# A change to a kernel

A Trainium2 kernel in Tile. Each change is traced through the code before it is run; then its result is given, and at the end why.

## The inputs

From the reference program:

~~~python
D_MODEL = 1024
BATCH = 1
SEQ = 256
DEPTH = 2
GRID_W = 64
CTX_LEN = 256
HEAD_DIM = 64
A_HEADS = 6
A_KV_HEADS = 2
WINDOW = 128
B_HEADS = 4
NA_ROWS = 8
NA_COLS = 16
C_HEADS = 6
C_KV_HEADS = 2
MIX_WIDTH = (A_HEADS + B_HEADS + C_HEADS) * HEAD_DIM
Q_BLOCK = 128
ROPE_BASE = 10000.0
N_EXPERTS = 16
N_EXPERT_GROUPS = 4
TOP_K = 2
D_EXPERT = 512
EXPERT_BLOCK = 512
N_MOD = 6
LN_EPS = 1e-6
QK_EPS = 1e-6
NEG_INF = -1e30
DEEPNORM_ALPHA = (2 * DEPTH) ** 0.25
DEEPNORM_BETA = (8 * DEPTH) ** -0.25
PROJ_SIZES = (A_HEADS * HEAD_DIM, A_KV_HEADS * HEAD_DIM, A_KV_HEADS * HEAD_DIM,
              B_HEADS * HEAD_DIM, B_HEADS * HEAD_DIM, B_HEADS * HEAD_DIM,
              C_HEADS * HEAD_DIM, C_KV_HEADS * HEAD_DIM, C_KV_HEADS * HEAD_DIM)
PROJ_WIDTH = sum(PROJ_SIZES)
VALUE_SLOTS = (2, 5, 8)
kernel_name = 'hybrid_dit_parallel_heads_grouped_moe'
_drawn_inputs = setup_inputs
def setup_inputs(seed: int = 0) -> dict:
    key = jax.random.key(seed)
    ks = jax.random.split(key, 21)
    nrm = jax.random.normal
    f32 = jnp.float32
    col_scale = np.concatenate([np.full((s,), DEEPNORM_BETA if i in VALUE_SLOTS else 1.0, np.float32)
                                for i, s in enumerate(PROJ_SIZES)])
    return {
        'x': nrm(ks[0], (BATCH, SEQ, D_MODEL), f32),
        'c': nrm(ks[1], (BATCH, D_MODEL), f32),
        'ctx': nrm(ks[2], (BATCH, CTX_LEN, D_MODEL), f32),
        'c_ctx': nrm(ks[3], (D_MODEL,), f32),
        'w_in': nrm(ks[4], (DEPTH, D_MODEL, PROJ_WIDTH), f32) * (D_MODEL ** -0.5) * jnp.asarray(col_scale),
        'w_out': nrm(ks[5], (DEPTH, MIX_WIDTH, D_MODEL), f32) * (MIX_WIDTH ** -0.5 * DEEPNORM_BETA),
        'sink': 0.5 * nrm(ks[6], (DEPTH, A_HEADS), f32),
        'rpb': 0.1 * nrm(ks[7], (DEPTH, B_HEADS, 2 * NA_ROWS - 1, 2 * NA_COLS - 1), f32),
        'q_gain': 1.0 + 0.05 * nrm(ks[8], (DEPTH, HEAD_DIM), f32),
        'k_gain': 1.0 + 0.05 * nrm(ks[9], (DEPTH, HEAD_DIM), f32),
        'w_ada': nrm(ks[10], (DEPTH, D_MODEL, N_MOD * D_MODEL), f32) * (0.1 * D_MODEL ** -0.5),
        'b_ada': 0.01 * nrm(ks[11], (DEPTH, N_MOD * D_MODEL), f32),
        'ln1_g': 1.0 + 0.05 * nrm(ks[12], (DEPTH, D_MODEL), f32),
        'ln1_b': 0.01 * nrm(ks[13], (DEPTH, D_MODEL), f32),
        'ln2_g': 1.0 + 0.05 * nrm(ks[14], (DEPTH, D_MODEL), f32),
        'ln2_b': 0.01 * nrm(ks[15], (DEPTH, D_MODEL), f32),
        'w_router': nrm(ks[16], (D_MODEL, N_EXPERTS), f32) * (D_MODEL ** -0.5),
        'router_bias': 0.01 * nrm(ks[17], (N_EXPERTS,), f32),
        'w1': nrm(ks[18], (DEPTH, N_EXPERTS, D_MODEL, D_EXPERT), f32) * (D_MODEL ** -0.5),
        'w3': nrm(ks[19], (DEPTH, N_EXPERTS, D_MODEL, D_EXPERT), f32) * (D_MODEL ** -0.5),
        'w2': nrm(ks[20], (DEPTH, N_EXPERTS, D_EXPERT, D_MODEL), f32) * (D_EXPERT ** -0.5 * DEEPNORM_BETA),
    }
def setup_inputs(seed=0):
    import zlib
    import numpy as np
    out = dict(_drawn_inputs(seed))
    spreads = {}
    factors = {'sink': 38.277, 'rpb': 22.873, 'q_gain': 8.0, 'k_gain': 5.395}
    for name, (base, spread) in spreads.items():
        noise = np.random.default_rng([zlib.crc32(name.encode()), seed]).standard_normal(out[name].shape)
        drawn = base * np.exp(spread * noise) if base else spread * noise
        out[name] = jnp.asarray(drawn.astype(out[name].dtype))
    for name, factor in factors.items():
        out[name] = (out[name] * factor).astype(out[name].dtype)
    return out
~~~

## The kernel

This version passes the check below. Parts that the changes do not touch are left out, as marked.

~~~python
from contextlib import ExitStack
import numpy as np
import concourse.bass as bass
import concourse.tile as tile
from concourse import mybir
from concourse._compat import with_exitstack
F32 = mybir.dt.float32
F32R = mybir.dt.float32r
BF16 = mybir.dt.bfloat16
I32 = mybir.dt.int32
U32 = mybir.dt.uint32
AF = mybir.ActivationFunctionType
ALU = mybir.AluOpType
AX = mybir.AxisListType
PSUM = bass.MemoryType.PSUM
DRAM = bass.MemoryType.DRAM
P = 128
D = 1024
KT = 8
L = 2
NT_LAT = 2
GRID_W = 64
N_TOK = 512
HD = 64
NE = 16
DE = 512
CAP = (96, 60)
ALPHA = float((2 * L) ** 0.25)
EPS = 1e-6
NEG = -1e30
RPB_W = 127
BIG_TOK = 16384.0
RING_A = 3
ADA_EARLY = 2
RING_U = 4
RING_B = 4
XS_UNIT = 1
DEPTH = 4
PACE = (10, 11)
G_SPLITS = 4
MOE_G = (20,)
WARM = (0, 20, 5, 4, 12, 0)
A_ORDER = (0, 3, 1, 4, 2, 5)
CONSTS = {}
_off = 0
for _n, _w in (("ident", 128), ("bmask", 64), ("sel", 2), ("cosx", 128), ("sinx", 128), ("iota", 128),               ("ig", 4), ("ie", 16), ("aux", 5), ("tri", 128), ("maskA", 256), ("ones", 128), ("big", 8)):
    if _n == "tri":
        N_KEEP = _off
    CONSTS[_n] = (_off, _w)
    _off += _w
N_CONST = _off
def const_blob():
# ... lines 53 to 60 left out
    m1 = np.where(i[None, :] >= i[:, None], 0.0, NEG)
    put("maskA", np.concatenate([m0, m1], 1))
# ... lines 63 to 73 left out
    c[0, CONSTS["big"][0]] = BIG_TOK
    put("aux", np.concatenate([i[:, None], np.broadcast_to(P * np.arange(4) - BIG_TOK, (P, 4))], 1))
# ... lines 76 to 80 left out
def layers(ctx: ExitStack, tc: tile.TileContext, x_in, x_ctx, c_in, w_in, w_out, w_ada, rows_in, lnv, sink, gains, rpbp,
           w_router, rbias, w1, w3, w2, consts, ln2c, bcol_in, out, dbg=None):
    nc = tc.nc
    V, S, G, T = nc.vector, nc.scalar, nc.gpsimd, nc.tensor
    def dump(name, ap):
        if dbg is not None and name in dbg:
            nc.sync.dma_start(dbg[name], ap)
    cpool = ctx.enter_context(tc.tile_pool(name="const", bufs=1))
    xpool = ctx.enter_context(tc.tile_pool(name="xs", bufs=1))
    ring = ctx.enter_context(tc.tile_pool(name="ring", bufs=RING_A))
    ringu = ctx.enter_context(tc.tile_pool(name="ringu", bufs=RING_U))
    wsp = ctx.enter_context(tc.tile_pool(name="wsp", bufs=3))
    sm = ctx.enter_context(tc.tile_pool(name="sm", bufs=6))
    dpool = ctx.enter_context(tc.tile_pool(name="dram", bufs=1, space=DRAM))
    cst = cpool.tile([P, N_KEEP], F32, name="cst")
    cT = cpool.tile([P, KT, 2], F32, name="cT")
    S.dma_start(cT, c_in)
    xs = xpool.tile([P, 4, D], F32, name="xs")
# ... lines 99 to 107 left out
    c2 = ringu.tile([P, 2048], F32, tag="wu", name="c2")[:, :N_CONST - N_KEEP]
    S.dma_start(c2, consts[:, N_KEEP:])
# ... lines 110 to 116 left out
    trib, onesb, big = cb("tri"), cb("ones"), cb("big")
# ... lines 118 to 121 left out
    G.tensor_scalar(out=nsink, in0=sinkb, scalar1=-1.0, scalar2=None, op0=ALU.mult)
# ... lines 123 to 136 left out
    S.activation(out=csil[:, :, 0:2], in_=cT, func=AF.Silu)
# ... lines 138 to 141 left out
    keep = {}
    def unit(src, pool=ring, tag="w"):
        t = pool.tile([P, 2048], F32, tag=tag, name="w")
        keep["unit"] = nc.sync.dma_start(t, src)
        return t
    def order(a, b, kind):
        tc.add_manual_dep(a.ins, b.ins.name, mybir.DependencyInfo(kind, mybir.DependencyReason.DATA), reason="order")
    zb = zeros.bitcast(BF16)
    def warm(n, bank, after=None):
        for _ in range(n):
            m = T.matmul(bank[:, 256:512], zb[:, :P], zb, start=True, stop=True)
            if after is not None:
                order(m, after, mybir.DependencyClass.NoSync)
            keep["warm"] = m
    def split_w(w, n=1024, eng=V, pair=None):
# ... lines 157 to 159 left out
        c = S.copy(h, w)
        d = eng.tensor_tensor(out=lo, in0=w, in1=h.bitcast(F32), op=ALU.subtract)
        if "head" in keep:
            first = keep["head"]
            order(c, first.pop(0) if len(first) > 1 else first[0], mybir.DependencyClass.NoSync)
        if "index" in keep and eng is V:
            order(d, keep["index"], mybir.DependencyClass.NoSync)
        return h, lo
    def mm3(out_, ah, al, bh, bl, start, stop):
        T.matmul(out_, ah, bh, start=start, stop=False)
        T.matmul(out_, ah, bl, start=False, stop=False)
        keep["product"] = T.matmul(out_, al, bh, start=False, stop=stop)
    def rsqrt(v, n):
        yi = sm.tile([P, n], I32, tag="rs_i", bufs=2, name="yi")
        V.tensor_scalar(out=yi, in0=v.bitcast(I32), scalar1=1, scalar2=None, op0=ALU.logical_shift_right)
        y = sm.tile([P, n], F32, tag="rs_y", bufs=2, name="y")
        V.tensor_scalar(out=y.bitcast(I32), in0=yi, scalar1=-1.0, scalar2=float(0x5F3759DF), op0=ALU.mult,
                        op1=ALU.add)
        for _ in range(3):
            a = sm.tile([P, n], F32, tag="rs_a", bufs=2, name="a")
            V.tensor_tensor(out=a, in0=y, in1=y, op=ALU.mult)
            b = sm.tile([P, n], F32, tag="rs_b", bufs=2, name="b")
            V.scalar_tensor_tensor(out=b, in0=a, scalar=-0.5, in1=v, op0=ALU.mult, op1=ALU.mult)
            y2 = sm.tile([P, n], F32, tag="rs_y", bufs=2, name="y2")
# ... lines 184 to 186 left out
    def stats(r, after=()):
        st = sm.tile([P, 2, 6], F32, tag="bnst", name="st")
        for j in range(2):
            d = V.bn_stats(out=st[:, j], in_=r[j])
            for a in after:
                order(d, a, mybir.DependencyClass.NoSync)
        mv = sm.tile([P, 2], F32, tag="bnmv", name="mv")
        V.bn_aggr(out=mv, in_=st)
        sd = sm.tile([P, 1], F32, tag="sd", name="sd")
        keep["root"] = S.activation(out=sd, in_=mv[:, 1:2], func=AF.Sqrt, bias=epsc)
        ve = sm.tile([P, 1], F32, tag="ve", name="ve")
        keep["moments"] = V.tensor_scalar(out=ve, in0=mv[:, 1:2], scalar1=EPS, scalar2=None, op0=ALU.add)
        def rstd():
            y = sm.tile([P, 1], F32, tag="ny", name="y")
            V.reciprocal(y, sd)
            a = sm.tile([P, 1], F32, tag="na", name="a")
# ... lines 203 to 205 left out
            nmr = sm.tile([P, 1], F32, tag="nmr", name="nmr")
# ... lines 207 to 219 left out
    def mod_row(l, v, r):
        return modd[l][v].rearrange("(g r) c -> r g c", r=32)[r].partition_broadcast(P)
# ... lines 222 to 230 left out
        acc = ps.tile([P, 512], F32, tag=tag, name="adat")
# ... lines 232 to 239 left out
    def ada(l, v, ps, tag):
# ... lines 241 to 266 left out
        elif v == 4:
# ... lines 268 to 270 left out
            sums = sm.tile([P, 2, 2, NE], F32, tag="rsum", name="sums", bufs=1)
# ... lines 272 to 283 left out
    ysum = [dpool.tile([n * P, D], F32, name=f"ysum{l}") for l, n in enumerate((4, 2))]
# ... lines 285 to 313 left out
        for _ in steps:
# ... lines 315 to 318 left out
        V.tensor_tensor(out=t, in0=sc, in1=lncol[:, 1][:, None, :].to_broadcast([P, 2, KT]), op=ALU.mult)
        V.tensor_tensor(out=sh, in0=sh, in1=t, op=ALU.add)
        V.tensor_tensor(out=sc, in0=sc, in1=lncol[:, 0][:, None, :].to_broadcast([P, 2, KT]), op=ALU.mult)
    def pre_moe(l, sb, sr):
# ... lines 323 to 325 left out
        with ExitStack() as st, ExitStack() as su:
            with ExitStack() as sa:
# ... lines 328 to 436 left out
                u_hl = [[ringu.tile([P, 2048], F32, tag="wu", name="u").bitcast(F32R).rearrange("p (k c) -> p k c", k=KT)
                         for _ in range(2)] for r in range(2)]
                with ExitStack() as sp:
# ... lines 440 to 445 left out
                    if l == 0:
                        early = [ap_.tile([P, 5120], F32, tag=tag, name="early") for tag in ("qkAB", "qkC")]
                        early = [t[:, u * 2048:u * 2048 + 2048] for t in early for u in range(2)]
                        def place(src):
                            if not early:
                                return unit(src)
                            t = early.pop(0)
                            nc.sync.dma_start(t, src)
                            return t
# ... lines 455 to 489 left out
                        t2 = wp.tile([P, 512], F32, tag="wb", name="t2")
# ... lines 491 to 499 left out
                    def finish(grp, t, src, lo, rs=None):
# ... lines 501 to 506 left out
                        if grp == "A" and t < 2:
                            src = rope(src, t, 0, 8, cosx[:, t], sinx[:, t])
                        elif grp == "C":
                            for h0, h1, i in ((0, 6, 0), (6, 8, 2)):
# ... lines 511 to 513 left out
                                dst = src[:, h0 * HD:h1 * HD].rearrange("p (h d) -> p h d", d=HD)
# ... lines 515 to 581 left out
                                sq = wp.tile([P, 512], F32, tag="wb", name="sq")
# ... lines 583 to 623 left out
                with ExitStack() as sp:
# ... lines 625 to 627 left out
                    o_hl = [ringu.tile([P, 2048], F32, tag="wu", name="o").bitcast(F32R).rearrange(
                        "p (x k c) -> p x k c", x=2, k=KT) for _ in range(n_out)]
# ... lines 630 to 650 left out
                    for t in range(n_out):
                        for a in range(0, KT, 4):
# ... lines 653 to 656 left out
                            oh = o_hl[t][:, 0, a:a + 4]
# ... lines 658 to 667 left out
            rt = sr.enter_context(tc.tile_pool(name="rt", bufs=1, side="right"))
            bcp = st.enter_context(tc.tile_pool(name="bc", bufs=1, side="right"))
            tmp = st.enter_context(tc.tile_pool(name="tmp", bufs=2, side="right"))
            ringb = sb.enter_context(tc.tile_pool(name="ringb", bufs=RING_B))
# ... lines 672 to 692 left out
                hl = ringb.tile([P, 2048], F32, tag="wb", name="hl") if kt in early else wos.tile(
                    [P, 2048], F32, tag=f"hl{kt}", name="hl")
# ... lines 695 to 699 left out
            def product(t, n, kt, acc):
# ... lines 701 to 703 left out
            def residual(t, n, z, acc):
                V.tensor_tensor(out=z[:, half[n]], in0=acc, in1=mods[t // 2][0][:, half[n]], op=ALU.mult)
                V.scalar_tensor_tensor(out=z[:, half[n]], in0=xs[:, t, half[n]], scalar=ALPHA, in1=z[:, half[n]],
                                       op0=ALU.mult, op1=ALU.add)
            def post_norm(t, z):
                _, gg, bb = mods[t // 2]
                mean, rstd = stats([z[:, h] for h in half])
                u2 = tmp.tile([P, D], F32, tag="u2", name="u2")
                if t < n_out - 1:
# ... lines 713 to 721 left out
                    S.activation(out=xs[:, t], in_=z, func=AF.Identity, scale=y, bias=nmr)
                else:
                    y, nmr = rstd()
                    order(S.activation(out=sm.tile([P, 1], F32, tag="sd", name="sigmoid"), in_=epsc, func=AF.Sigmoid),
                          keep["root"], mybir.DependencyClass.NoSync)
                    S.activation(out=xs[:, t], in_=z, func=AF.Identity, scale=y, bias=nmr)
                    order(G.tensor_tensor(out=u2, in0=xs[:, t], in1=gg, op=ALU.mult), keep["normed"],
# ... lines 729 to 732 left out
                keep["late"] = eng.tensor_tensor(out=xs[:, t], in0=xs[:, t], in1=lg, op=ALU.mult)
                keep["normed"] = eng.tensor_tensor(out=xs[:, t], in0=xs[:, t], in1=lb, op=ALU.add)
                S.dma_start(ysum[l][t * P:(t + 1) * P], xs[:, t])
                return z, mean, y
            def router(t, z, mean, y):
                r = t // 2
                for hf in range(2):
                    tp = pt2.tile([P, 512], F32, tag="tp", name="ztp")
                    for k in range(4):
                        kt = hf * 4 + k
                        T.transpose(tp[:, k * P:(k + 1) * P], z[:, kt * P:(kt + 1) * P], ident)
                    zt = tmp.tile([P, 512], F32, tag="zt", name="zt")
                    S.copy(zt, tp)
                    for k in range(4):
                        kt = hf * 4 + k
                        keep["logits"] = T.matmul(lgt[:, t * NE:(t + 1) * NE], zt[:, k * P:(k + 1) * P], wsc[:, r, kt],
                                                  start=(kt == 0), stop=(kt == 7))
                lo = aff[:, t]
                ms = sm.tile([P, NE], F32, tag="ms", name="ms", bufs=2)
# ... lines 752 to 755 left out
            for t in range(n_out):
                acc = [pp.tile([P, 512], F32, tag="acc", name="oacc") for n in range(2)]
                z = tmp.tile([P, D], F32, tag="z", name="z")
                if t == 0:
                    for kt in range(KT):
                        ws.append(w_half(kt))
                        for n in range(2):
                            product(t, n, kt, acc[n])
# ... lines 764 to 783 left out
            warm(WARM[0], lgt, keep["product"])
            router(*before)
            S.activation(out=aff, in_=aff, func=AF.Sigmoid)
            dump(f"x1_{l}", xs)
            dump(f"aff{l}", aff)
        return ringb, rt, u2d, aff
    def route(l, aff, nt, mp, ps):
        cap = CAP[l]
# ... lines 792 to 794 left out
        gs, g2 = tt("gs", [P, nt, 8]), tt("g2", [P, nt, 4])
        G.memset(gs, 4 * NEG)
        V.tensor_tensor(out=sel, in0=aff, in1=rbb[:, None, :].to_broadcast(sh), op=ALU.add)
        s4 = sel.rearrange("p t (g e) -> p (t g) e", e=4)
        hi, lo = tt("hi", [P, nt * 4, 2]), tt("lo", [P, nt * 4, 2])
        V.tensor_tensor(out=hi, in0=s4[:, :, 0::2], in1=s4[:, :, 1::2], op=ALU.max)
        V.tensor_tensor(out=lo, in0=s4[:, :, 0::2], in1=s4[:, :, 1::2], op=ALU.min)
        g2f = g2.rearrange("p t g -> p (t g)")
        h1 = tt("h1", [P, nt * 4])
        V.tensor_tensor(out=h1, in0=hi[:, :, 0], in1=hi[:, :, 1], op=ALU.min)
        V.tensor_tensor(out=g2f, in0=lo[:, :, 0], in1=lo[:, :, 1], op=ALU.max)
        V.tensor_tensor(out=hi[:, :, 0], in0=hi[:, :, 0], in1=hi[:, :, 1], op=ALU.max)
        V.tensor_tensor(out=g2f, in0=g2f, in1=h1, op=ALU.max)
        V.tensor_tensor(out=gs[:, :, 0:4], in0=hi[:, :, 0].rearrange("p (t g) -> p t g", g=4), in1=g2, op=ALU.add)
        def top(src, key):
            m8, i8 = tt(f"m8{key}", [P, nt, 8]), tt(f"i8{key}", [P, nt, 8], U32)
            for t in range(nt):
                V.max(out=m8[:, t], in_=src[:, t])
            for t in range(nt):
                V.max_index(out=i8[:, t], in_max=m8[:, t], in_values=src[:, t])
# ... lines 815 to 817 left out
        gi = top(gs, "g")
        off = tt("off", [P, nt, 4])
        V.tensor_tensor(out=off, in0=cc("ig")[:, None, :].to_broadcast([P, nt, 4]),
                        in1=gi[:, :, 0:1].to_broadcast([P, nt, 4]), op=ALU.not_equal)
        V.scalar_tensor_tensor(out=s4, in0=off.rearrange("p t g -> p (t g)").unsqueeze(2).to_broadcast([P, nt * 4, 4]),
                               scalar=NEG, in1=s4, op0=ALU.mult, op1=ALU.add)
        ei = top(sel, "e")
        ohs = []
        for k in range(2):
            oh = tt(f"oh{k}")
            V.tensor_tensor(out=oh, in0=cc("ie")[:, None, :].to_broadcast(sh), in1=ei[:, :, k:k + 1].to_broadcast(sh),
                            op=ALU.is_equal)
            ohs.append(oh)
        nr = nt // 2
        aux = tt("auxg", [P, nt, NE, 2 + 3 * nr], BF16)
        if nr > 1:
            G.memset(aux, 0.0)
        ic = cc("aux")
        G.tensor_copy(aux[:, :, :, 0], ic[:, 0:1].unsqueeze(2).to_broadcast(sh))
        G.tensor_copy(aux[:, :, :, 1], ic[:, 1:1 + nt].unsqueeze(2).to_broadcast(sh))
        ohb = tt("ohb", sh, BF16)
        V.tensor_tensor(out=ohb, in0=ohs[0], in1=ohs[1], op=ALU.add)
        pp = ps.tile([P, 512], F32, tag="ix", name="posp")
        for t in range(nt):
            for t0 in range(t + 1):
                T.matmul(pp[:, t * NE:(t + 1) * NE], trib if t0 == t else onesb, ohb[:, t0], start=(t0 == 0),
                         stop=(t0 == t))
        for t in range(nt):
            T.matmul(pp[:, 128:128 + NE], onesb, ohb[:, t], start=(t == 0), stop=(t == nt - 1))
        chosen, gsum = tt("chosen"), tt("gsum", [P, nt])
        V.tensor_tensor(out=chosen, in0=aff, in1=ohb, op=ALU.mult)
        V.reduce_sum(out=gsum, in_=chosen, axis=AX.X)
        V.reciprocal(gsum, gsum)
        gate = tt("gate")
        V.tensor_tensor(out=gate, in0=chosen, in1=gsum.unsqueeze(2).to_broadcast(sh), op=ALU.mult)
        for k in range(3):
            for r in range(nr):
                c = slice(2 * r, 2 * r + 2)
                part = aux[:, c, :, 2 + 3 * r + k]
# ... lines 857 to 859 left out
        posm = tt("posm")
        V.tensor_scalar(out=posm, in0=ohb, scalar1=-1.0, scalar2=4096.0, op0=ALU.add, op1=ALU.mult)
        V.tensor_tensor(out=posm, in0=posm, in1=pp[:, 0:nt * NE].rearrange("p (t e) -> p t e", e=NE), op=ALU.add)
        dump(f"posm{l}", posm)
        most, most_i = tt("most", [P, 1]), tt("most_i", [P, 1], I32)
        counts = tt("counts", [P, NE])
        V.tensor_copy(counts, pp[:, 128:128 + NE])
        V.reduce_max(out=most, in_=counts, axis=AX.X)
        V.tensor_copy(most_i, most)
        return posm, aux, counts, most_i
    class Experts:
        def __init__(self, l, nt, u2d, m1, m2, ps1, ps2):
            self.m1 = m1
# ... lines 873 to 906 stand in the diff
            lo = pool.tile([P, kk, P], F32R, tag=tag + "l", name="lo")
            for a in range(0, kk, 4):
                tp = self.ps2.tile([P, 512], F32, tag="tp", name="tp")
                for k in range(4):
                    d = T.transpose(tp[:, k * P:k * P + cap], src[:cap, (a + k) * P:(a + k + 1) * P], ident[:cap, :cap])
                    if after is not None:
                        order(d, after, mybir.DependencyClass.NoSync)
                tv = tp.rearrange("p (k c) -> p k c", k=4)[:, :, :cap]
                keep["moved"] = S.copy(h[:, a:a + 4, :cap], tv)
                keep["rest"] = V.tensor_tensor(out=lo[:, a:a + 4, :cap], in0=tv, in1=h[:, a:a + 4, :cap].bitcast(F32),
                                               op=ALU.subtract)
            return h, lo
        def up(self, m, x, pieces, pairs={}):
            cap = self.cap
            xh, xl = x
            a = self.ps1.tile([P, 512], F32, tag=f"h{m}", name="hacc")
# ... lines 923 to 932 left out
            hs = self.m2.tile([P, DE], F32, tag="hs", name="hs")
            S.activation(out=hs[:cap], in_=a[:cap], func=AF.Silu)
            return hs
        def gated(self, hs, a):
            V.tensor_tensor(out=hs[:self.cap], in0=hs[:self.cap], in1=a[:self.cap], op=ALU.mult)
            return hs
        def result(self, hs, pieces, pairs={}):
            cap = self.cap
            hh, hlo = self.transposed(hs, DE, "g", after=keep["warm"] if pairs else None)
            if pairs:
                keep["index"], keep["head"] = keep["rest"], [keep["moved"]]
            acc = [self.ps1.tile([P, 512], F32, tag=f"y{n}", name="yacc") for n in range(2)]
            for k in range(4):
                wh, wl = pieces[k] if k in pairs else split_w(pieces[k], eng=G if 20 + k in MOE_G else V)
                for n in range(2):
                    mm3(acc[n][:cap], hh[:, k, :cap], hlo[:, k, :cap], wh[:, half[n]], wl[:, half[n]],
                        start=(k == 0), stop=(k == 3))
            return acc
        def gates(self, gs):
            g = self.m2.tile([P, D], F32, tag="gt", name="gt", bufs=1)
            order(G.tensor_scalar(out=g[:self.cap], in0=self.bcs[0][:self.cap], scalar1=gs[:self.cap, 0:1], scalar2=None,
                                  op0=ALU.mult), keep["gather"], mybir.DependencyClass.NoSync)
            if self.nt > 2:
                V.scalar_tensor_tensor(out=g[:self.cap], in0=self.bcs[1][:self.cap], scalar=gs[:self.cap, 1:2],
                                       in1=g[:self.cap], op0=ALU.mult, op1=ALU.add)
            return g
        def add(self, acc, gs, ii, dst, soon=False):
            cap = self.cap
            g = self.gates(gs)
            y = self.m2.tile([P, D], F32, tag="y", name="y")
            for n in range(2):
                if soon:
                    V.tensor_tensor(out=y[:cap, half[n]], in0=acc[n][:cap], in1=g[:cap, half[n]], op=ALU.mult)
                else:
                    S.copy(y[:cap, half[n]], acc[n][:cap])
            if not soon:
                G.tensor_tensor(out=y[:cap], in0=y[:cap], in1=g[:cap], op=ALU.mult)
            G.indirect_dma_start(dst, bass.IndirectOffsetOnAxis(ap=ii[:cap], axis=0), y[:cap], None,
                                 bounds_check=self.nt * P - 1, oob_is_err=False, compute_op=ALU.add)
    def moe(l, ringb, rt, u2d, aff, nt, sb, ahead):
        cap = CAP[l]
        with ExitStack() as st:
            mp = st.enter_context(tc.tile_pool(name="moe", bufs=1, side="right"))
            m1 = st.enter_context(tc.tile_pool(name="moe1", bufs=2))
            m2 = st.enter_context(tc.tile_pool(name="moe2", bufs=2))
            ps1 = st.enter_context(tc.tile_pool(name="ps1", bufs=1, space=PSUM))
            ps2 = st.enter_context(tc.tile_pool(name="ps2", bufs=2, space=PSUM))
            spare = ps1.tile([P, 512], F32, name="spare")
            warm(WARM[1], spare, keep["logits"])
            posm, aux, counts, most = route(l, aff, nt, rt, ps1)
            ex = Experts(l, nt, u2d, m1, m2, ps1, ps2)
            ex.bcs = [xs[:, r] for r in range(2)] if l < L - 1 else [mp.tile([P, D], F32, name="bcm")]
            order_of_use = [(w1, 0), (w3, 0)] + [we for e in range(NE) for we in ((w1, e + 1), (w2, e), (w3, e + 1))
                                                 if we[0] is w2 or we[1] < NE]
            order_of_use = [w[l, e, u] for w, e in order_of_use for u in range(2)]
            n_slots = RING_A + RING_U + RING_B
            recent, units = [], []
            def eunit():
                i = len(recent)
                if i == n_slots and XS_UNIT:
                    t = xs[:, 2:4].rearrange("p t c -> p (t c)")
                else:
                    j = (i - (i > n_slots and XS_UNIT)) % n_slots
                    pool = (ring, "w") if j < RING_A else (ringb, "wb") if 0 <= j - RING_A - RING_U + 1 < RING_B else (
                        ringu, "wu")
                    t = pool[0].tile([P, 2048], F32, tag=pool[1], name="w")
                d = nc.sync.dma_start(t, order_of_use[i])
                recent.append(d)
                if i == n_first:
                    order(d, first_gather, mybir.DependencyClass.Sync)
                if i >= n_first:
                    order(d, recent[i - DEPTH], mybir.DependencyClass.Sync)
                units.append(t)
            def load():
                while len(units) < 2:
                    eunit()
                us = [units.pop(0) for _ in range(2)]
                return [u[:, i * 1024:i * 1024 + 1024] for u in us for i in range(2)]
            n_first = n_slots + XS_UNIT
            for _ in range(n_first):
                eunit()
            first = load()
# ... lines 1015 to 1021 stand in the diff
                    order(a, b, mybir.DependencyClass.NoSync)
                for i, d in enumerate(recent[PACE[0]:PACE[1]]):
                    order(d, keep["u2 written"], mybir.DependencyClass.NoSync)
                for d in recent[PACE[1]:]:
                    order(d, mark, mybir.DependencyClass.Sync)
            for r in range(nt // 2):
                order(G.dma_start(ex.bcs[r].rearrange("p (g c) -> p g c", g=4), mod_row(l, 3, r)), first_gather,
                      mybir.DependencyClass.NoSync)
            with tc.If(nc.values_load(most[0:1, 0:1], min_val=0, max_val=nt * P) > cap):
                rnd = m2.tile([P, NE], F32, name="rnd", bufs=1)
                rounds = m2.tile([P, NE], I32, name="rounds", bufs=1)
                V.memset(rnd, 0.0)
                n_max = -(-nt * P // cap) - 1
                for r in range(n_max):
                    V.scalar_tensor_tensor(out=rnd, in0=counts, scalar=float((r + 1) * cap), in1=rnd, op0=ALU.is_gt,
                                           op1=ALU.add)
                V.tensor_copy(rounds, rnd)
                with tc.For_i(0, NE, 1) as e:
                    class Quarters:
                        def __init__(self, w):
                            self.w = w
                        def __getitem__(self, i):
                            t = m2.tile([P, D], F32, tag="y", name="wo")
                            src = self.w[l, bass.ds(e, 1), i // 2].rearrange("o p c -> (o p) c")
                            nc.sync.dma_start(t, src[:, i % 2 * 1024:i % 2 * 1024 + 1024])
                            return split_w(t, pair=[m1.tile([P, D], F32, tag="xg", name="wos").bitcast(F32R)
                                                    for _ in range(2)])
                    pc = m2.tile([P, nt], F32, tag="pc", name="pc", bufs=1)
                    V.tensor_copy(pc, posm[:, :, bass.ds(e, 1)].rearrange("p t o -> p (t o)"))
                    axe = m2.tile([P, nt, 2 + 3 * nt // 2], BF16, tag="axe", name="axe", bufs=1)
                    V.tensor_copy(axe, aux[:, :, bass.ds(e, 1)].rearrange("p t o c -> p t (o c)"))
                    n = nc.values_load(rounds[0:1, bass.ds(e, 1)], min_val=0, max_val=n_max)
                    with tc.For_i(0, n, 1):
                        V.tensor_scalar(out=pc, in0=pc, scalar1=-float(cap), scalar2=None, op0=ALU.add)
                        xg, gs, ii = ex.tokens(pc, axe)[:3]
                        x = ex.transposed(xg, D, "x")
# ... lines 1058 to 1064 stand in the diff
            with tc.high_priority():
                x = ex.transposed(toks[0][0], D, "x", after=keep["warm"])
            keep["index"] = keep["rest"]
            hs = ex.up(0, x, first)
            del keep["index"]
            for e in range(NE):
                xn = ex.transposed(toks[e + 1][0], D, "x") if e + 1 < NE else None
                pairs = {}
                if e == NE - 1:
                    pairs = {2: [m1.tile([P, KT, P], F32R, tag=tag, name=tag).rearrange("p k c -> p (k c)")
                                 for tag in ("xh", "xl")]}
                    more = {0: [m1.tile([P, D], F32, tag="xg", name="xg").bitcast(F32R) for _ in range(2)]}
                hs = ex.gated(hs, ex.up(1, x, load(), pairs))
                if e + 2 < NE:
                    toks.append(ex.tokens(posm[:, :, e + 2], aux[:, :, e + 2]))
                if e == NE // 2 and l == L - 1:
                    norm = [xs[:, 2 + i] for i in range(2)]
                    for i, tl in enumerate(norm):
                        order(G.dma_start(tl.rearrange("p (g c) -> p g c", g=4), ln_row(l, 2 + i)), keep["gather"],
# ... lines 1084 to 1086 left out
                hn = ex.up(0, xn, load())
                ex.add(ex.result(hs, load()), *toks[e][1:3], ysum[l], e == NE - 2)
                x, hs = xn, hn
            oht = rt.tile([P, D], F32, tag="xg", name="oht")[:, :nt * P].bitcast(F32R).rearrange("p (t c) -> p t c", c=P)
            tp = ps2.tile([P, 1024], BF16, tag="tp", name="tp")
            for t in range(nt):
                T.transpose(tp[:cap, t * P:(t + 1) * P], toks[-1][3][:, t], identb)
            V.tensor_copy(oht[:cap].rearrange("p t c -> p (t c)"), tp[:cap, :nt * P])
            yu = [ringb.tile([P, 2048], F32, tag="wb", name="yu") for _ in range(nt // 2)]
            ys = [yu[t // 2][:, t % 2 * D:t % 2 * D + D] for t in range(nt)]
            piece = load()
            g = ex.gates(toks[-1][1])
            parts = [ringu.tile([P, 2048], F32R, tag="wu", name="parts") for _ in range(nt - nt // 4)]
            parts = [u[:, i * D:i * D + D] for u in parts for i in range(2)]
            if nt > 2:
                parts += [m1.tile([P, KT, P], F32R, tag=tag, name=tag).rearrange("p k c -> p (k c)") for tag in ("xh", "xl")]
            heads, rests = [], []
            for t in range(nt):
                keep["sums"] = nc.sync.dma_start(ys[t], ysum[l][t * P:(t + 1) * P])
                heads.append(S.copy(parts[2 * t], ys[t]))
                rests.append((G if t in (1, 2) else V).tensor_tensor(out=parts[2 * t + 1], in0=ys[t],
# ... lines 1108 to 1110 left out
            warm(WARM[4], spare, keep["product"])
            acc = ex.result(hs, piece, more)
            del keep["index"], keep["head"]
            last_product = keep["product"]
            ahead(order)
            yl = ringb.tile([P, 2048], F32, tag="wb", name="yl")
            yl = [yl[:, i * D:i * D + D].bitcast(F32R) for i in range(2)]
            yt = m2.tile([P, D], F32, tag="y", name="yt")
            for n in range(2):
                hh, lo = [y[:cap, half[n]] for y in yl]
                V.tensor_tensor(out=yt[:cap, half[n]], in0=acc[n][:cap], in1=g[:cap, half[n]], op=ALU.mult)
                head = S.copy(hh, yt[:cap, half[n]])
                d = V.tensor_tensor(out=lo, in0=yt[:cap, half[n]], in1=hh.bitcast(F32), op=ALU.subtract)
            if nt > 2:
                order(heads[3], head, mybir.DependencyClass.NoSync)
                order(rests[3], d, mybir.DependencyClass.NoSync)
            order(S.activation(out=sm.tile([P, 1], F32, tag="sd", name="sqrt"), in_=epsc, func=AF.Sqrt), head,
                  mybir.DependencyClass.NoSync)
            def summed(t):
                if t == 2:
                    acc = [ps1.tile([P, 512], F32, tag="ix", name="racc"), spare]
                else:
                    pool, tags = ((ps1, ("h0", "h1")), (ps2, ("tp", "tp")), None, (ps1, ("y0", "y1")))[t]
                    acc = [pool.tile([P, 512], F32, tag=tag, name="racc") for tag in tags]
                for n in range(2):
                    for i, part in enumerate(parts[2 * t:2 * t + 2]):
                        keep["summed"] = T.matmul(acc[n], identr, part[:, half[n]], start=i == 0, stop=False)
                        order(keep["summed"], last_product, mybir.DependencyClass.NoSync)
                return acc
            accs, ready = [summed(t) for t in range(2)], []
            warm(WARM[5], spare, keep["summed"])
            for t in range(nt):
                acc = accs[t] if t < 2 else summed(t)
                for n in range(2):
                    for i in range(2):
                        T.matmul(acc[n], oht[:cap, t], yl[i][:cap, half[n]], start=False, stop=i == 1)
                mean, rstd = stats(acc, ([keep["moments"]] if t > 0 else []) + ready[t - 2:t - 1])
                if l < L - 1:
                    y, nmr = rstd()
                    ready.append(keep["stats"])
                    if t == nt - 1:
                        V.tensor_scalar(out=xs[:, t, half[1]], in0=acc[1], scalar1=mean, scalar2=y, op0=ALU.subtract,
                                        op1=ALU.mult)
                    for n in range(1 if t == nt - 1 else 2):
                        S.activation(out=xs[:, t, half[n]], in_=acc[n], func=AF.Identity, scale=y, bias=nmr)
                else:
# ... lines 1157 to 1160 left out
                    y, _ = rstd()
# ... lines 1162 to 1166 left out
            dump(f"x2_{l}", xs)
    for l in range(L):
        with ExitStack() as sb, ExitStack() as sr:
            ringb, rt, u2d, aff = pre_moe(l, sb, sr)
            def ahead(order):
                if l == 0:
                    for u in range(RING_A):
                        first_units.append(unit(w_in[1, u]))
                        order(keep["unit"], keep["sums"], mybir.DependencyClass.NoSync)
            moe(l, ringb, rt, u2d, aff, 2 if l == L - 1 else 4, sb, ahead)
def arrange(inp):
# ... lines 1178 to 1194 left out
    tok = lambda a: cont(a.reshape(2, P, D).transpose(1, 0, 2))
    out["x"] = tok(f("x"))
    out["ctx"] = tok(f("ctx"))
    cs = np.stack([f("c").reshape(D), f("c_ctx").reshape(D)])
# ... lines 1199 to 1201 left out
    pairs_of_rows = lambda a, n: cont(a.reshape(a.shape[:-2] + (n, 2, P, D)).swapaxes(-3, -2)).reshape(
        a.shape[:-2] + (n, P, 2048))
    out["w_out"] = pairs_of_rows(f("w_out")[:, rows], 4)
    wa = f("w_ada").reshape(L, D, 6, D).transpose(0, 2, 1, 3)
    out["w_ada"] = pairs_of_rows(wa, 4)
    out["w_ada"][0, :2] = wa[0, :2].reshape(2, KT, P, 4, 256).transpose(0, 3, 2, 1, 4).reshape(2, 4, P, 2048)
    vec = np.concatenate([f("b_ada").reshape(L, 6, D), f("ln1_g")[:, None], f("ln1_b")[:, None]], 1)
# ... lines 1209 to 1221 left out
    out["w2"] = pairs_of_rows(f("w2"), 2)
# ... lines 1223 to 1225 left out
ORDER = ["x", "ctx", "c", "w_in", "w_out", "w_ada", "rows", "lnv", "sink", "gains", "rpb", "w_router", "router_bias",
         "w1", "w3", "w2", "consts", "ln2c", "bcol"]
def kernel(**inputs):
# ... lines 1229 to 1233 left out
    for name in ORDER:
        a = np.ascontiguousarray(arr[name])
        feeds[f"in_{name}_dram"] = a
        args.append(nc.dram_tensor(f"in_{name}_dram", a.shape, mybir.dt.from_np(a.dtype), kind="ExternalInput").ap())
    args.append(nc.dram_tensor("out_0_dram", (256, D), F32, kind="ExternalOutput").ap())
# ... lines 1239 to 1242 left out
~~~

## The check

Each version is built for the chip and then run in the instruction-level simulator with its race detector on. The run must end, and the outputs must be finite and agree with the reference within bounds. A version can fail by a data race, a semaphore race, a deadlock, NaN or inf, wrong values, a read of memory that it has not written, or a refusal by the build. The simulator fills memory that was never written with NaN and refuses most reads of bytes that still belong to an earlier tile. Tile gives a tile its slot at its first write; tiles of one tag take their slots in the order in which the code first writes them, while other ready work may be reordered; a deadlock over slots is found when the kernel is built.

## Change 1, to the kernel above

~~~diff
--- before.py
+++ after.py
@@ -873,34 +873,41 @@
             self.l, self.nt, self.cap, self.u2d = l, nt, CAP[l], u2d
             self.m2, self.ps1, self.ps2 = m2, ps1, ps2
         def tokens(self, pm, ax):
-            return self.fetched(*self.slots(pm, ax, self.ps1.tile([P, 512], F32, tag="ix", name="ix")))
-        def slots(self, pm, ax, ix, pool=None):
+            ix = self.ps1.tile([P, 512], F32, tag="ix", name="ix")
+            oh = self.slots(pm)
+            self.sums(oh, ax, ix, 0, 2 + 3 * self.nt // 2)
+            gs = self.tokens_gates(ix)
+            xg, ii = self.fetched(ix)
+            return xg, gs, ii, oh
+        def slots(self, pm, pool=None):
             nt, cap = self.nt, self.cap
             oh = (pool or self.m1).tile([P, nt, cap], BF16, tag="oh", name="oh")
             V.tensor_tensor(out=oh, in0=cc("iota")[:, None, :cap].to_broadcast([P, nt, cap]),
                             in1=pm.unsqueeze(2).to_broadcast([P, nt, cap]), op=ALU.is_equal)
-            n = 2 + 3 * nt // 2
-            gx = ix if pool is None else self.ps1.tile([P, 512], F32, tag="ix", name="gx")
-            for a, b, to in ((0, 2, ix), (2, n, gx)) if pool else ((0, n, ix),):
-                T.matmul(to[:cap, a:b], onesb[:, :cap], big[:, a:b], start=True, stop=False)
-                for t in range(nt):
-                    keep["product"] = T.matmul(to[:cap, a:b], oh[:, t], ax[:, t, a:b], start=False, stop=(t == nt - 1))
-            return oh, ix, gx
-        def fetched(self, oh, ix, gx, pool=None):
+            return oh
+        def sums(self, oh, ax, ix, a, b):
+            nt, cap = self.nt, self.cap
+            T.matmul(ix[:cap, a:b], onesb[:, :cap], big[:, a:b], start=True, stop=False)
+            for t in range(nt):
+                keep["product"] = T.matmul(ix[:cap, a:b], oh[:, t], ax[:, t, a:b], start=False, stop=(t == nt - 1))
+        def tokens_gates(self, ix):
+            nt, cap = self.nt, self.cap
+            gs = sm.tile([P, 2], F32, tag="gs", name="gs")
+            V.tensor_reduce(out=gs[:cap, :nt // 2], in_=ix[:cap, 2:2 + 3 * nt // 2].rearrange("p (r k) -> p r k", k=3),
+                            axis=AX.X, op=ALU.add)
+            return gs
+        def fetched(self, ix, pool=None):
             nt, cap = self.nt, self.cap
             ii = sm.tile([P, 1], I32, tag="ixi", name="ii")
             fi = sm.tile([P, 1], F32, tag="fi", name="fi")
             V.tensor_reduce(out=fi[:cap], in_=ix[:cap, 0:2], axis=AX.X, op=ALU.add)
             keep["found"] = V.tensor_copy(ii[:cap], fi[:cap])
-            gs = sm.tile([P, 2], F32, tag="gs", name="gs")
-            V.tensor_reduce(out=gs[:cap, :nt // 2], in_=gx[:cap, 2:2 + 3 * nt // 2].rearrange("p (r k) -> p r k", k=3),
-                            axis=AX.X, op=ALU.add)
             xg = (pool or self.m1).tile([P, D], F32, tag="xg", name="xg")
             G.memset(xg[:cap], 0.0)
             keep["gather"] = G.indirect_dma_start(xg[:cap], None, self.u2d,
                                                   bass.IndirectOffsetOnAxis(ap=ii[:cap], axis=0),
                                                   bounds_check=nt * P - 1, oob_is_err=False)
-            return xg, gs, ii, oh
+            return xg, ii
         def transposed(self, src, n, tag, after=None):
             kk, cap, pool = n // P, self.cap, self.m1 if tag == "x" else self.m2
             h = pool.tile([P, kk, P], F32R, tag=tag + "h", name="h")
@@ -1015,7 +1022,9 @@
             for i in range(2):
                 first[i] = split_w(first[i], eng=G)
             with tc.high_priority():
-                toks = [ex.fetched(*ex.slots(posm[:, :, 0], aux[:, :, 0], spare, rt), pool=rt)]
+                oh = ex.slots(posm[:, :, 0], rt)
+                ex.sums(oh, aux[:, :, 0], spare, 0, 2)
+                xg, ii = ex.fetched(spare, rt)
                 first_gather = keep["gather"]
                 mark = G.memset(sm.tile([P, 1], F32, tag="mark", name="mark", bufs=1), 0.0)
                 for a, b in ((keep["late"], keep["found"]), (mark, first_gather)):
@@ -1058,7 +1067,11 @@
                         hs = ex.gated(ex.up(0, x, Quarters(w1)), ex.up(1, x, Quarters(w3)))
                         ex.add(ex.result(hs, Quarters(w2)), gs, ii, ysum[l])
             with tc.high_priority():
-                S.activation(out=sm.tile([P, 1], F32, tag="sd", name="silu")[:cap], in_=toks[0][1][:cap, 0:1], func=AF.Silu)
+                ix = ps1.tile([P, 512], F32, tag="ix", name="ix")
+                ex.sums(oh, aux[:, :, 0], ix, 2, 2 + 3 * nt // 2)
+                gs = ex.tokens_gates(ix)
+                toks = [(xg, gs, ii, oh)]
+                S.activation(out=sm.tile([P, 1], F32, tag="sd", name="silu")[:cap], in_=gs[:cap, 0:1], func=AF.Silu)
             warm(WARM[2], spare, keep["product"])
             toks.append(ex.tokens(posm[:, :, 1], aux[:, :, 1]))
             warm(WARM[3], spare, keep["product"])
~~~

### Trace

1. The diff, in order.
 - `tokens`: allocates `ix` (ps1, tag "ix"), then calls `slots`, `sums` over columns 0 to n, `tokens_gates`, `fetched`, and returns `xg, gs, ii, oh`.
 - `slots`: builds only `oh` (BF16, tag "oh", pool m1 or rt).
 - `sums`: one group of matmuls into `ix[:cap, a:b]`.
 - `tokens_gates`: `gs` (sm, tag "gs") from columns 2 onward.
 - `fetched`: `ii`, `fi`, `xg`, memset, gather; returns two values.
 - First token set before the `tc.If`: `oh`, `sums(..., spare, 0, 2)`, and `xg, ii = ex.fetched(spare, rt)`.
 - After the `tc.If`: a new `ix` tile, `sums` over 2 to n, `gs`, then `toks = [(xg, gs, ii, oh)]` and the Silu table touch on `gs`.

2. Shapes in `sums`. For l=0, nt=4: n = 2 + 12//2 = 8, and `big` is 8 columns wide, so `big[:, 2:8]` fits. `aux` has 2 + 3*nr = 8 columns. For l=1, nt=2: n = 5, and `aux` has 5. Output rows are cap = 96 or 60, and `oh[:, t]` is [128, cap]. One group opens with `start=True` and its last trip t = nt-1 has `stop=True`. Operands are BF16 in SBUF with F32 output in PSUM. These are legal.

3. Does the split of columns 0:2 and 2:n over two banks break an accumulation? By the Trainium skill's PSUM page, a starting matmul clears has_written over the whole bank in the quadrants it writes. `spare` receives columns 0:2 only; its `warm` matmuls start and stop on columns 256:512 before and after. The removed code also put columns 0:2 in `spare` and the rest in a separate "ix" tile. In the new "ix" tile only the one group 2:n is open. The arithmetic is unchanged for the gates.

4. Tag "ix" in ps1, bufs=1. First writes in code order: `posp` in `route`, then the `ix` of `tokens` inside the `tc.If`, then the new `ix` after it, then the one of expert 1. `posp` is read by `posm` and `counts`, both before the If. The in-loop `ix` is read by `tokens_gates` and `fetched` inside the loop. The new `ix` is read only by the reduction right behind it. Each earlier tile has its last reader before the next first write, so this tag does not stall.

5. `oh` lives across the If. It comes from `rt` (bufs=1, tag "oh"); the in-loop `slots(pm)` uses m1. Between its two uses, is the Python name `oh` rebound? Inside the If body the line is `xg, gs, ii = ex.tokens(pc, axe)[:3]`, which takes three values and leaves `oh` alone. `route` has its own `oh` as a local of another function. `oh` is still the rt tile at the new `sums`.

6. The same question for `xg` and `ii`. Before the If, `xg, ii = ex.fetched(spare, rt)` binds them to the rt gather tile and its index. Neither `with tc.If` nor `with tc.For_i` opens a Python scope; the body is traced unconditionally, once. The only nested scope there is `class Quarters`, which does not hold the assignment. So `xg, gs, ii = ex.tokens(pc, axe)[:3]` rebinds both names in `moe` itself. The old code had stored the tuple in `toks[0]` before the If, out of reach of this rebinding. Now `toks = [(xg, gs, ii, oh)]` stands after it; `gs` is bound anew just above, but `xg` and `ii` are the tiles of the overflow loop.

7. Who then uses those? `x = ex.transposed(toks[0][0], D, "x", after=keep["warm"])` transposes the loop's `xg`, an m1 tile of tag "xg", after the If. `ex.add(..., *toks[e][1:3], ...)` at e=0 scatters with the loop's `ii`.

8. Slots of m1 tag "xg", bufs=2, inside the loop body. First writer: `G.memset(xg[:cap], 0.0)` in `fetched`, taking one slot. Next, `ex.up(0, x, Quarters(w1))` asks for pieces; each `__getitem__` makes `pair=[m1.tile([P, D], F32, tag="xg", name="wos")... for _ in range(2)]`. `split_w` writes a head by `S.copy(h, w)` and a remainder by `tensor_tensor` into `lo`. The remainder is computed from `h`, so both tiles of the pair are live together: two slots of two. That needs `xg` released first.

9. Before the change, the last accessor of the loop's `xg` was `x = ex.transposed(xg, D, "x")` in the same body, before the pieces, so the slot came back. After the change its accessors include the eight transposes of step 7, which are traced after the If. The release depends on all accessors. The If body is scheduled as one unit, so those later transposes cannot move into it. Piece 0 of w1 takes the remaining slot for its head, and its remainder then waits for `xg`'s slot; that slot waits for transposes behind the If; the If waits for the remainder. This is a cycle.

10. Could the priority of the later block break it? `with tc.high_priority()` around the transposes changes ordering among ready work, but they stand outside the If block and cannot interleave with its interior. The cycle also does not depend on how many tokens an expert has, as it arises from the traced body.

11. If the slots were somehow granted, the run would still be wrong: with every count at or below cap the If is not taken, so the loop's `xg` and `ii` are never written, while the transposes of expert 0 read `xg`. With the If taken, they would hold another expert's rows. That is a later fault of the same rebinding.

12. The remaining places. `keep["product"]` is set by the new `sums` before `warm(WARM[2], ...)`. `keep["found"]` and `keep["gather"]` are set in `fetched` before `order(...)` and `first_gather`. The Silu touch reads `gs[:cap, 0:1]`, written by `tokens_gates` over `:nt // 2` columns. None of these fails. `oht` in rt tag "xg" finds the original gather tile with only its early accessors.

13. Weighing. The rebinding of `xg` inside the If body is certain on every schedule. Its first consequence is the slot cycle in m1 tag "xg", which would be met while the kernel is built; the read of unwritten memory would come only at run time, should the build let it through. The forecast is a deadlock over slots.

Verdict before the run: it deadlocks (chance of passing: 3 in 100).

### Result

The version deadlocked.

~~~text
DeadlockException: Deadlock detected!
Tile wo_3558 (needed by I-3559, InstDMACopy from kernel.py::1055) is waiting for a slot of tag 'y' of pool 'moe2' (bufs=2); all of that tag's slots are held by wo_3534, wo_3546.
Tile wos_3537 (needed by I-3539, InstTensorTensor from kernel.py::161) is waiting for a slot of tag 'xg' of pool 'moe1' (bufs=2); all of that tag's slots are held by wos_3536, xg_3512.
If the tiles on a line above must be live at the same time, raise bufs= for their tag or give some of them another tag.
  line 1252, in kernel: with tile.TileContext(nc, schedule_with_timeline_sim=True) as tc:
~~~

## Trying a fix

Steps 6, 8 and 9 found this: `xg_3512` is the rebound loop tile, `wos_3536` the head, `wos_3537` the remainder that I-3539 cannot write. `wo_3558`, behind `wo_3534` and `wo_3546`, follows from that stall. Repair: keep expert 0's pair under names the loop leaves alone.

~~~diff
--- before.py
+++ after.py
@@ -1025,5 +1025,5 @@
                 oh = ex.slots(posm[:, :, 0], rt)
                 ex.sums(oh, aux[:, :, 0], spare, 0, 2)
-                xg, ii = ex.fetched(spare, rt)
+                xg_first, ii_first = ex.fetched(spare, rt)
                 first_gather = keep["gather"]
                 mark = G.memset(sm.tile([P, 1], F32, tag="mark", name="mark", bufs=1), 0.0)
@@ -1071,5 +1071,5 @@
                 ex.sums(oh, aux[:, :, 0], ix, 2, 2 + 3 * nt // 2)
                 gs = ex.tokens_gates(ix)
-                toks = [(xg, gs, ii, oh)]
+                toks = [(xg_first, gs, ii_first, oh)]
                 S.activation(out=sm.tile([P, 1], F32, tag="sd", name="silu")[:cap], in_=gs[:cap, 0:1], func=AF.Silu)
             warm(WARM[2], spare, keep["product"])
~~~

The loop's `xg` is then last read by the transposes in its own body, so its slot returns before the pairs of `wos`. Expert 0 again uses the gather tile of `rt` and its index. No tile is added. What remains is the later gate group in tag `ix`, whose earlier tiles have all their readers before it, and `oh`, which stays live across the If in `rt`. Neither shows a second fault, so a pass is likely. Chance of passing: 91 in 100.

The patched version passed the check.

The pass confirms that separate names for expert 0's tile and index let the build order the instructions. The patch cures the fault, adds no order and gives up nothing: the gate columns are still summed after the If. The pass does not show whether the overflow loop ran, and the patched version was not run on a chip. `oh` and `gs` needed no new name, as the loop leaves `oh` alone and `gs` is bound again after it.

## Why change 1 failed

A tile keeps its slot until all its accessors are done, and the instructions of a `tc.If` are scheduled as one unit, so a reader traced behind the block, of a tile that the block itself writes, cannot free a slot that the block itself needs. Before change 1, `toks = [ex.fetched(...)]` stored expert 0's tuple ahead of the If, so rebinding the names in the loop did it no harm.

On a chip. The build stops while the instructions are being ordered, so no program exists and nothing reaches a chip.

The trace in hindsight. The forecast was right. Step 6 decided it by finding the rebound names, and steps 8 and 9 counted two slots of tag "xg" against three live tiles, as the message shows.

One side remark is too wide: step 11's "they would hold another expert's rows". The inner loop runs only for experts with rounds above zero, so if expert 0 alone overflows, its own later-round rows would be held. That step's outcome at run time was not tested, since the failing version was never built.

The trace did not foresee the wait on tag 'y', which follows from the same stall. The result settles step 10's doubt: `tc.high_priority()` did not break the cycle.

To carry over. When a use of a tile moves past a `tc.If` or `tc.For_i` body, check whether the traced body rebinds the same Python name: a later read then takes the body's tile instead of the earlier one, and keeps that tile's slot held to the end of the block, which deadlocks where the block itself needs the slot.
